# Adaptive-modulation projection recast on PE column tiles with a folding matmul, and the LRU gate square moved to another engine

A Trainium2 kernel in Tile, reviewed for correctness before it was run.

## The reference

~~~python
import math
import jax, jax.numpy as jnp
from jax import lax
import numpy as np
D_MODEL = 1024
BATCH = 1
SEQ = 256
DEPTH = 2
DEC_BATCH = 1
DEC_SEQ = 1024
PAST_LEN = 512
GRID_W = 64
HEAD_DIM = 64
N_Q_HEADS = 8
N_KV_HEADS = 2
Q_PER_KV = N_Q_HEADS // N_KV_HEADS
ATTN_W = N_Q_HEADS * HEAD_DIM
KV_W = N_KV_HEADS * HEAD_DIM
Q_BLOCK = 128
ROPE_THETA = 10000.0
ATTN_SCALE = HEAD_DIM ** -0.5
HY_W = 512
HY_SHORT = 3
HY_BANDS = 16
HY_EMB = 2 * HY_BANDS + 1
HY_FH = 64
HY_DECAY_MIN = math.log(100.0) / 1.5
HY_DECAY_MAX = math.log(100.0) / 0.3
LRU_W = 512
LRU_BLOCKS = 8
LRU_BS = LRU_W // LRU_BLOCKS
LRU_CONV = 4
LRU_C = 8.0
D_MIX = ATTN_W + HY_W + LRU_W
PROJ_SIZES = (ATTN_W, KV_W, KV_W, ATTN_W, HY_W, HY_W, HY_W, HY_W, LRU_W, LRU_W)
D_PROJ = sum(PROJ_SIZES)
PROJ_SPLITS = tuple(int(s) for s in np.cumsum(PROJ_SIZES)[:-1])
EPS = 1e-6
F32 = jnp.float32
kernel_name = 'hymba_flow_hybrid_step'
def rmsnorm(x, g):
    xf = x.astype(F32)
    y = xf * lax.rsqrt(jnp.mean(xf * xf, axis=-1, keepdims=True) + EPS)
    return (y * g.astype(F32)).astype(x.dtype)
def dwconv_centred(x, w, b):
    K = w.shape[0]
    L = x.shape[1]
    left = (K - 1) // 2
    xp = jnp.pad(x, ((0, 0), (left, K - 1 - left), (0, 0)))
    y = b
    for j in range(K):
        y = y + xp[:, j:j + L] * w[j]
    return y
def axial_rope(x):
    L = x.shape[1]
    rows = L // GRID_W
    row = jnp.repeat(jnp.arange(rows), GRID_W).astype(F32)
    col = jnp.tile(jnp.arange(GRID_W), rows).astype(F32)
    n_freq = HEAD_DIM // 4
    inv = ROPE_THETA ** (-jnp.arange(n_freq, dtype=F32) / n_freq)
    ang = jnp.concatenate([row[:, None] * inv, col[:, None] * inv], axis=-1)
    cos = jnp.cos(ang)[None, :, None, :]
    sin = jnp.sin(ang)[None, :, None, :]
    xf = x.astype(F32).reshape(x.shape[:-1] + (HEAD_DIM // 2, 2))
    x1, x2 = xf[..., 0], xf[..., 1]
    out = jnp.stack([x1 * cos - x2 * sin, x1 * sin + x2 * cos], axis=-1)
    return out.reshape(x.shape).astype(x.dtype)
def blocked_attention(q, k, v):
    B, Lq, H, Dh = q.shape
    nb = Lq // Q_BLOCK
    qb = q.reshape(B, nb, Q_BLOCK, N_KV_HEADS, Q_PER_KV, Dh).transpose(1, 0, 2, 3, 4, 5)
    def one_block(qblk):
        s = jnp.einsum('bqkgd,bskd->bkgqs', qblk, k).astype(F32) * ATTN_SCALE
        p = jax.nn.softmax(s, axis=-1).astype(v.dtype)
        return jnp.einsum('bkgqs,bskd->bqkgd', p, v)
    o = lax.map(one_block, qb)
    return o.transpose(1, 0, 2, 3, 4, 5).reshape(B, Lq, H * Dh)
def hyena_filter(L, p):
    t = jnp.linspace(0.0, 1.0, L, dtype=F32)[:, None]
    w = 2.0 * math.pi * jnp.arange(L, dtype=F32)[:, None] / L
    f = jnp.linspace(1e-4, HY_BANDS - 1, HY_BANDS, dtype=F32)[None, :]
    feats = jnp.concatenate([t, jnp.cos(f * w), -jnp.sin(f * w)], axis=-1)
    freq = p['hy_filt_freq'].astype(F32)
    hdn = jnp.sin(freq[0] * (feats @ p['hy_filt_w1'].astype(F32) + p['hy_filt_b1'].astype(F32)))
    hdn = jnp.sin(freq[1] * (hdn @ p['hy_filt_w2'].astype(F32) + p['hy_filt_b2'].astype(F32)))
    h = (hdn @ p['hy_filt_w3'].astype(F32)) * jnp.exp(-t * p['hy_filt_decay'].astype(F32))
    h_fwd, h_bwd = h[:, :HY_W], h[:, HY_W:]
    filt = jnp.concatenate([h_fwd, jnp.zeros((1, HY_W), F32), h_bwd[:0:-1]], axis=0)
    return filt / jnp.sum(jnp.abs(filt), axis=0, keepdims=True)
def long_conv(z, filt, bias):
    L = z.shape[1]
    zf = z.astype(F32)
    y = jnp.fft.irfft(jnp.fft.rfft(zf, n=2 * L, axis=1) * jnp.fft.rfft(filt, n=2 * L, axis=0)[None],
                      n=2 * L, axis=1)[:, :L]
    return (y + zf * bias.astype(F32)).astype(z.dtype)
def _lin_combine(e1, e2):
    a1, b1 = e1
    a2, b2 = e2
    return a1 * a2, a2 * b1 + b2
def rg_lru(xc, wa, ba, wx, bx, lam, h0, reverse):
    B, L, W = xc.shape
    xf = xc.astype(F32)
    xb = xf.reshape(B, L, LRU_BLOCKS, LRU_BS)
    r = jax.nn.sigmoid(jnp.einsum('blnc,ncd->blnd', xb, wa.astype(F32)).reshape(B, L, W) + ba.astype(F32))
    i = jax.nn.sigmoid(jnp.einsum('blnc,ncd->blnd', xb, wx.astype(F32)).reshape(B, L, W) + bx.astype(F32))
    log_a = -LRU_C * r * jax.nn.softplus(-lam.astype(F32))
    a = jnp.exp(log_a)
    b = jnp.sqrt(-jnp.expm1(2.0 * log_a)) * (i * xf)
    if reverse:
        a, b = a[:, ::-1], b[:, ::-1]
    b = b.at[:, 0].add(a[:, 0] * h0.astype(F32))
    _, hs = lax.associative_scan(_lin_combine, (a, b), axis=1)
    h_last = hs[:, -1]
    if reverse:
        hs = hs[:, ::-1]
    return hs, h_last
def mixer_layer(x, cvec, p, ctx_k=None, ctx_v=None, ctx_h=None):
    B, L, _ = x.shape
    latent = ctx_k is not None
    mod = jnp.dot(jax.nn.silu(cvec.astype(F32)), p['w_ada'].astype(F32)) + p['b_ada'].astype(F32)
    shift, scale, gate = jnp.split(mod[:, None, :], 3, axis=-1)
    h = (rmsnorm(x, p['norm_g']).astype(F32) * (1.0 + scale) + shift).astype(x.dtype)
    u = jnp.einsum('bld,de->ble', h, p['w_in'])
    q, k, v, g_attn, hy_x0, hy_x1, hy_v, g_hy, lru_x, g_lru = jnp.split(u, PROJ_SPLITS, axis=-1)
    q = rmsnorm(q.reshape(B, L, N_Q_HEADS, HEAD_DIM), p['q_norm_g'])
    k = rmsnorm(k.reshape(B, L, N_KV_HEADS, HEAD_DIM), p['k_norm_g'])
    v = v.reshape(B, L, N_KV_HEADS, HEAD_DIM)
    if latent:
        q = axial_rope(q)
        k_all = jnp.concatenate([ctx_k.astype(k.dtype), axial_rope(k)], axis=1)
        v_all = jnp.concatenate([ctx_v.astype(v.dtype), v], axis=1)
    else:
        k_all, v_all = k, v
    y_attn = blocked_attention(q, k_all, v_all)
    hz = dwconv_centred(jnp.concatenate([hy_x0, hy_x1, hy_v], axis=-1), p['hy_short_w'], p['hy_short_b'])
    x0, x1, hv = jnp.split(hz, 3, axis=-1)
    y_hy = x0 * long_conv(x1 * hv, hyena_filter(L, p), p['hy_bias'])
    xc = dwconv_centred(lru_x, p['lru_conv_w'], p['lru_conv_b'])
    h0 = ctx_h if latent else jnp.zeros((B, 2, LRU_W), F32)
    y_f, h_f = rg_lru(xc, p['lru_wa'][0], p['lru_ba'][0], p['lru_wx'][0], p['lru_bx'][0],
                      p['lru_lambda'][0], h0[:, 0], False)
    y_b, h_b = rg_lru(xc, p['lru_wa'][1], p['lru_ba'][1], p['lru_wx'][1], p['lru_bx'][1],
                      p['lru_lambda'][1], h0[:, 1], True)
    y_lru = (y_f + y_b).astype(x.dtype)
    mix = jnp.concatenate([y_attn * jax.nn.silu(g_attn), y_hy * jax.nn.silu(g_hy),
                           y_lru * jax.nn.silu(g_lru)], axis=-1)
    out = jnp.einsum('ble,ed->bld', mix, p['w_out'])
    x_new = (x.astype(F32) + gate * out.astype(F32)).astype(x.dtype)
    return x_new, k, v, jnp.stack([h_f, h_b], axis=1).astype(x.dtype)
def setup_inputs(seed: int = 0) -> dict:
    key = jax.random.key(seed)
    ks = iter(jax.random.split(key, 48))
    def nrm(shape, s):
        return jax.random.normal(next(ks), shape, F32) * s
    a_c = jax.random.uniform(next(ks), (DEPTH, 2, LRU_W), F32, 0.9, 0.999)
    sig = a_c ** (1.0 / LRU_C)
    return {
        'x_prompt': nrm((BATCH, SEQ, D_MODEL), 1.0),
        'x_sample': nrm((DEC_BATCH, DEC_SEQ, D_MODEL), 1.0),
        'cache_k': nrm((DEC_BATCH, DEPTH, PAST_LEN, N_KV_HEADS, HEAD_DIM), 1.0),
        'cache_v': nrm((DEC_BATCH, DEPTH, PAST_LEN, N_KV_HEADS, HEAD_DIM), 1.0),
        'state_lru': nrm((DEC_BATCH, DEPTH, 2, LRU_W), 0.5),
        'c': nrm((DEC_BATCH, D_MODEL), 1.0),
        'c_ctx': nrm((D_MODEL,), 1.0),
        'norm_g': 1.0 + nrm((DEPTH, D_MODEL), 0.02),
        'w_ada': nrm((DEPTH, D_MODEL, 3 * D_MODEL), D_MODEL ** -0.5),
        'b_ada': nrm((DEPTH, 3 * D_MODEL), 0.02),
        'w_in': nrm((DEPTH, D_MODEL, D_PROJ), D_MODEL ** -0.5),
        'q_norm_g': 1.0 + nrm((DEPTH, HEAD_DIM), 0.02),
        'k_norm_g': 1.0 + nrm((DEPTH, HEAD_DIM), 0.02),
        'hy_short_w': nrm((DEPTH, HY_SHORT, 3 * HY_W), HY_SHORT ** -0.5),
        'hy_short_b': nrm((DEPTH, 3 * HY_W), 0.02),
        'hy_filt_w1': nrm((DEPTH, HY_EMB, HY_FH), HY_EMB ** -0.5),
        'hy_filt_b1': nrm((DEPTH, HY_FH), 0.02),
        'hy_filt_w2': nrm((DEPTH, HY_FH, HY_FH), HY_FH ** -0.5),
        'hy_filt_b2': nrm((DEPTH, HY_FH), 0.02),
        'hy_filt_w3': nrm((DEPTH, HY_FH, 2 * HY_W), HY_FH ** -0.5),
        'hy_filt_freq': 1.0 + nrm((DEPTH, 2, HY_FH), 0.02),
        'hy_filt_decay': jax.random.uniform(next(ks), (DEPTH, 2 * HY_W), F32, HY_DECAY_MIN, HY_DECAY_MAX),
        'hy_bias': nrm((DEPTH, HY_W), 0.1),
        'lru_conv_w': nrm((DEPTH, LRU_CONV, LRU_W), LRU_CONV ** -0.5),
        'lru_conv_b': nrm((DEPTH, LRU_W), 0.02),
        'lru_wa': nrm((DEPTH, 2, LRU_BLOCKS, LRU_BS, LRU_BS), LRU_BS ** -0.5),
        'lru_ba': nrm((DEPTH, 2, LRU_W), 0.02),
        'lru_wx': nrm((DEPTH, 2, LRU_BLOCKS, LRU_BS, LRU_BS), LRU_BS ** -0.5),
        'lru_bx': nrm((DEPTH, 2, LRU_W), 0.02),
        'lru_lambda': jnp.log(sig) - jnp.log1p(-sig),
        'w_out': nrm((DEPTH, D_MIX, D_MODEL), D_MIX ** -0.5),
        'final_g': 1.0 + nrm((D_MODEL,), 0.02),
    }
def reference(x_prompt, x_sample, cache_k, cache_v, state_lru, c, c_ctx, norm_g, w_ada, b_ada, w_in,
              q_norm_g, k_norm_g, hy_short_w, hy_short_b, hy_filt_w1, hy_filt_b1, hy_filt_w2, hy_filt_b2,
              hy_filt_w3, hy_filt_freq, hy_filt_decay, hy_bias, lru_conv_w, lru_conv_b, lru_wa, lru_ba,
              lru_wx, lru_bx, lru_lambda, w_out, final_g):
    def layer_params(l):
        return {
            'norm_g': norm_g[l], 'w_ada': w_ada[l], 'b_ada': b_ada[l], 'w_in': w_in[l],
            'q_norm_g': q_norm_g[l], 'k_norm_g': k_norm_g[l],
            'hy_short_w': hy_short_w[l], 'hy_short_b': hy_short_b[l],
            'hy_filt_w1': hy_filt_w1[l], 'hy_filt_b1': hy_filt_b1[l],
            'hy_filt_w2': hy_filt_w2[l], 'hy_filt_b2': hy_filt_b2[l],
            'hy_filt_w3': hy_filt_w3[l], 'hy_filt_freq': hy_filt_freq[l],
            'hy_filt_decay': hy_filt_decay[l], 'hy_bias': hy_bias[l],
            'lru_conv_w': lru_conv_w[l], 'lru_conv_b': lru_conv_b[l],
            'lru_wa': lru_wa[l], 'lru_ba': lru_ba[l], 'lru_wx': lru_wx[l], 'lru_bx': lru_bx[l],
            'lru_lambda': lru_lambda[l], 'w_out': w_out[l],
        }
    y_p = x_prompt
    k_list, v_list, h_list = [], [], []
    for l in range(DEPTH):
        y_p, k_l, v_l, h_l = mixer_layer(y_p, c_ctx[None, :], layer_params(l))
        k_list.append(k_l)
        v_list.append(v_l)
        h_list.append(h_l)
    y_prompt = rmsnorm(y_p, final_g)
    new_k = jnp.stack(k_list, axis=1)
    new_v = jnp.stack(v_list, axis=1)
    new_lru = jnp.stack(h_list, axis=1)
    y_s = x_sample
    for l in range(DEPTH):
        y_s, _, _, _ = mixer_layer(y_s, c, layer_params(l), cache_k[:, l], cache_v[:, l], state_lru[:, l])
    y_sample = rmsnorm(y_s, final_g)
    return (y_prompt, y_sample, new_k, new_v, new_lru)
_drawn_inputs = setup_inputs
def setup_inputs(seed=0):
    import zlib
    import numpy as np
    out = dict(_drawn_inputs(seed))
    spreads = {}
    factors = {'cache_k': 8.0,
     'cache_v': 8.0,
     'q_norm_g': 8.0,
     'k_norm_g': 2.815,
     'hy_short_b': 8.0,
     'hy_filt_b1': 8.0,
     'hy_filt_b2': 8.0,
     'hy_filt_freq': 8.0,
     'lru_ba': 8.0,
     'lru_bx': 7.445,
     'final_g': 8.236,
     'hy_filt_decay': 3.4}
    for name, (base, spread) in spreads.items():
        noise = np.random.default_rng([zlib.crc32(name.encode()), seed]).standard_normal(out[name].shape)
        drawn = base * np.exp(spread * noise) if base else spread * noise
        out[name] = __import__('jax').numpy.asarray(drawn.astype(out[name].dtype))
    for name, factor in factors.items():
        out[name] = (out[name] * factor).astype(out[name].dtype)
    return out
~~~

## The kernel before

This version passed the check below.

Parts that the change does not touch are left out, as marked.

~~~python
import math
from contextlib import ExitStack
import numpy as np
import concourse.bass as bass
import concourse.tile as tile
from concourse import mybir
from concourse._compat import with_exitstack
F32 = mybir.dt.float32
F16 = mybir.dt.float16
AF = mybir.ActivationFunctionType
ALU = mybir.AluOpType
AX = mybir.AxisListType
ADD, SUB, MUL, MAX, MIN = ALU.add, ALU.subtract, ALU.mult, ALU.max, ALU.min
P = 128
DEPTH = 2
D = 1024
NL = 1024
NP = 256
T = NL + NP
PAST = 512
NK = PAST + NL + NP
GAP = 1026
W5 = 1288
CH = ((0, 512), (512, 512), (1024, 256))
KT = 8
NMIX = 12
SW = 256.0
SH = 16.0
SZ = 4.0
SY = 16.0
SF = 512.0
ISU = 1.0 / (SW * SH)
EPS = 1e-6
MAGIC = 12582912.0
MSC = 16.0
PSH = 8.0 * 12.0 * math.log(2.0)
TWO_PI_HI = 6.28125
TWO_PI_LO = 2.0 * math.pi - 6.28125
C45 = math.cos(math.pi / 4)
K1 = math.cos(math.pi / 8)
K3 = math.cos(3 * math.pi / 8)
TILES = (["k", "v"] + [f"q{h}{g}" for g in range(2) for h in "ab"] + [f"ga{i}" for i in range(4)]
         + [f"hy{n}{i}" for n in "0123" for i in range(4)] + [f"lx{i}" for i in range(4)]
         + [f"gl{i}" for i in range(4)])
TIDX = {n: i for i, n in enumerate(TILES)}
PRM = {}
BUFS = {"h": 8, "f": 4, "a": 8, "y": 8, "by": 6, "ld": 4, "bn": 4, "ba": 3, "wr": 4, "wh": 10, "acc": 2, "s": 2, "o": 2, "m": 2}
R_FS = 2.004
# ... lines 49 to 51 left out
R_FM = (5.06, 3.8)
R_L = (8.461, 15.631)
R_L3 = (1.423, 0.991)
R_A = 2.4
R_A0 = 0.456
R_A1 = 0.222
N_G, LAST = (4, 4), (2, 8)
EVERY = (5, 5)
FM = (1, 1)
EARLY = (28, 0)
PTAG = {"acc": "acc", "nacc": 3, "s": "s", "ns": 2, "o": "o", "no": 1, "m": "m", "nm": 2}
BM, VEARLY = 1, True
ORD = "cwwwwxwxwxwxwxwxwxwxwwwww"
AF0 = 0
QE = "G"
BE = "VVVVVVGGGV"
XL = "V"
CE = "V"
YE = "V"
GE = "V"
ME = "G"
LE = "VVV"
UE = "V"
TE = "VVVVVVVVVVVVV"
FE = "VGVVVGVG"
NE = "AVV"
HE = "A"
HLO = ((3,), (0,))
HFIRST = (0, 3, 6)
WENG = {"l": "V", "h": "V", "k": "V", "v": "V", "q": "G", "g": "V", "o": "V"}
SOON, SOON_RATE, SOON_FROM = ((2,), (1, 2)), 0.71, 4
SPLIT = "AG", "AG", "AV", "AG", "AG", "AV"
def _prm(name, n):
    PRM[name] = (sum(v[1] for v in PRM.values()), n)
for _n, _c in (("norm_g", 8), ("b_ada", 24), ("qga", 1), ("qgb", 1), ("kg", 1), ("sw", 36), ("sb", 12),
               ("hb", 4), ("lw", 16), ("lb", 4), ("ba", 8), ("bx", 8), ("lam", 8), ("h0", 8), ("final", 8)):
    _prm(_n, _c)
NPRM = sum(v[1] for v in PRM.values())
@with_exitstack
def hybrid_step(ctx, tc, xT, cT, w_ada, w_in, w_out, prm, fpk, w1, w2, w3, decay, ck, cv, wlru,
# ... lines 92 to 94 left out
    cp = ctx.enter_context(tc.tile_pool(name="cp", bufs=1))
    sp = ctx.enter_context(tc.tile_pool(name="sp", bufs=1))
    wp = ctx.enter_context(tc.tile_pool(name="wp", bufs=2))
    sm = ctx.enter_context(tc.tile_pool(name="sm", bufs=2))
    ps = ctx.enter_context(tc.tile_pool(name="ps", bufs=2, space=bass.MemoryType.PSUM))
    dr = ctx.enter_context(tc.tile_pool(name="dr", bufs=1, space=bass.MemoryType.DRAM))
    V, A, G, PE = nc.vector, nc.scalar, nc.gpsimd, nc.tensor
    uid = [0]
    ENG = {"V": V, "G": G}
# ... lines 104 to 106 left out
    def S(tag, shape=(P, W5), dt=F32):
        return sp.tile(list(shape), dt, tag=tag, name=nm(tag), bufs=BUFS[tag])
# ... lines 109 to 112 left out
    def PS(tag, shape=(P, 512)):
        tag = PTAG[tag]
        return ps.tile(list(shape), F32, tag=tag, name=nm(tag), bufs=PTAG["n" + tag])
# ... lines 116 to 138 left out
    def const(name, shape, src, dt=F32):
        t = cp.tile(list(shape), dt, name=name)
        load(t, src)
        return t
    eps_t = cp.tile([P, 1], F32, name="eps_t")
    V.memset(eps_t, EPS)
    lr_sp = cp.tile([P, DEPTH, 2, 8], F32, name="lr_sp")
    Hd = dr.tile([DEPTH, P, 2560], F16, name="Hd")
    modv = cp.tile([P, DEPTH, 24, 2], F32, name="modv")
    sh_t = cp.tile([P, DEPTH, 8, 2], F32, name="sh_t")
    sc_t = cp.tile([P, DEPTH, 8, 2], F32, name="sc_t")
    gt_t = cp.tile([P, DEPTH, 8, 2], F32, name="gt_t")
    fin_t = cp.tile([P, 8], F32, name="fin_t")
    hba = cp.tile([P, DEPTH, 16], F32, name="hba")
    Hl = dr.tile([DEPTH, 2, 8, P, 2, 256], F32, name="Hl")
    Hp = dr.tile([DEPTH, 2, 2, P, 2, 256], F32, name="Hp")
    Xs = dr.tile([KT, P, T], F32, name="Xs")
    Xp = dr.tile([KT, P, T], F32, name="Xp")
    Qd = dr.tile([2, 2, 2, P, T], F16, name="Qd")
    Md = dr.tile([8, P, 2, T], F16, name="Md")
    k1 = [cp.tile([P, NK], F16, name=f"k1{g}") for g in range(2)]
    k2 = [cp.tile([P, NK], F16, name=f"k2{g}") for g in range(2)]
    va = [cp.tile([P, NK // P, 2, 65], F16, name=f"va{g}") for g in range(2)]
# ... lines 162 to 165 left out
    def pv(l, name, i=0):
        o, n = PRM[name]
        return pr[:, l, o + i:o + i + 1]
    def pvs(l, name):
        o, n = PRM[name]
        return pr[:, l, o:o + n]
    def small_params():
        V.tensor_scalar(fin_t, pvs(0, "final"), -0.5, None, MUL)
        for l in range(DEPTH):
            o = PRM["qga"][0]
            V.tensor_scalar(pr[:, l, o:o + 3], pr[:, l, o:o + 3], -0.5, None, MUL)
            V.tensor_scalar(hba[:, l, :], pr[:, l, PRM["ba"][0]:PRM["ba"][0] + 16], 0.5, None, MUL)
            e = sm.tile([P, 8], F32, name=nm("e"), tag="e0")
            y = sm.tile([P, 8], F32, name=nm("y"), tag="e1")
            y2 = sm.tile([P, 8], F32, name=nm("y2"), tag="e2")
            z = sm.tile([P, 8], F32, name=nm("z"), tag="e3")
# ... lines 182 to 207 left out
    def filter_hidden(keep, w1_t, w2_t, ft):
        fbias = sm.tile([P, 8], F32, name="fbias", tag="e0")[:, 0:2]
        tt(fbias, fp[:, 0:2], fp[:, 2:4], MUL)
        ts = [Y().rearrange("p a b -> p (a b)") for _ in range(5)]
        rhs = [ft[c // 2][:33, 512 * (c % 2):512 * (c % 2) + 512] for c in range(5)]
        for st, wt in ((0, w1_t), (1, w2_t)):
            for c, t in enumerate(ts):
                y, k = t[:, :512], t[:, 512:1024]
                p = PS("m")
                PE.matmul(p, wt, rhs[c], start=True, stop=True)
                act(y, p, AF.Identity, scale=fp[:, 2 + st:3 + st], bias=fbias[:, st:st + 1])
                G.tensor_scalar(k, y, 1.0 / (2.0 * math.pi), MAGIC, MUL, ADD)
                G.tensor_scalar(k, k, 1.0, -MAGIC, MUL, ADD)
            for c, t in enumerate(ts):
# ... lines 222 to 303 left out
    def spectrum3(hl, a, b, q, src):
# ... lines 305 to 307 left out
        m = (0, 1, 2, 3) if q == 0 else (0, 1, 1, 2)
        x = PS("m", (P, 2, 256))
        for o in range(2):
            for k, (c, g) in enumerate(((m[2 * o], a), (m[2 * o + 1], b))):
                for j, (y, z) in enumerate(((0, 0), (0, 1), (1, 0))):
                    PE.matmul(x[:, o], cn[:, y, c], hl[:, z, g], start=(k == 0 and j == 0), stop=(k == 1 and j == 2))
        return x
    def filter_spectra(l):
        rows = slice(64 * l, 64 * l + 64)
        for hf in range(2):
# ... lines 318 to 327 left out
            for kind in (1, 0):
                nb = (16, 4)[kind]
                base = (0, 2048)[kind]
                F = [Y() for _ in range(nb // 4)]
                for b4 in range(nb // 4):
                    E = Y()
                    hd = B("ld", (P, 512), F16)
                    load(hd, Hd[l, :, base + 512 * b4:base + 512 * b4 + 512])
                    for j4 in range(4):
                        j = 4 * b4 + j4
                        bw = int(j >= nb // 2)
                        if j4 % 2 == 0:
                            p = PS("m", (P, 2, 256))
                        for x in range(2):
                            PE.matmul(p[:, j4 % 2], hd[:, P * j4:P * j4 + P], w3_t[:, x, bw],
                                      start=(x == 0), stop=(x == 1))
                        act(E[:, j4], dec[:, bw], AF.Exp, scale=ngt[:, 16 * kind + j:16 * kind + j + 1])
# ... lines 345 to 353 left out
                        ac = E
                    else:
                        tt(ac, ac, E, ADD, G)
                tt(ac[:, 0:2], ac[:, 0:2], ac[:, 2:4], ADD, ENG[FE[0]])
                tt(ac[:, 0], ac[:, 0], ac[:, 1], ADD, ENG[FE[1]])
                p = PS("m")
                PE.matmul(p[:, :256], ones, ac[:, 0], start=True, stop=True)
                norm = B("ld")
                rn, lag = norm[:, :256], norm[0:1, 256:]
                load(lag, hbias[:, l, 256 * hf:256 * hf + 256])
                V.reciprocal(rn, p[:, :256])
                V.tensor_scalar(lag, lag, SF, None, MUL)
                for i, f in enumerate(F):
                    tt(f, f, rn[:, None].to_broadcast([P, 4, 256]), MUL, ENG[FE[4 + i]])
                    yield
                tt(F[0][0:1, 0], F[0][0:1, 0], lag, ADD)
                if kind == 0:
                    u = [Y(), Y()]
                    for i in range(2):
                        tt(u[i], F[i], F[2 + i], ADD, ENG[FE[2]])
                        tt(F[2 + i], F[i], F[2 + i], SUB, ENG[FE[3]])
                    yield
                    gs = pairs16(u, F[2:], split4)
                else:
                    u, w = Y(), F[0]
                    tt(u[:, 0:2], w[:, 0:2], w[:, 2:4], ADD)
                    tt(w[:, 2:4], w[:, 0:2], w[:, 2:4], SUB)
                    tt(w[:, 0], u[:, 0], u[:, 1], ADD)
                    tt(w[:, 1], u[:, 0], u[:, 1], SUB)
                    w = split4(w)
                    gs = ((0, w, 0, 1), (1, w, 2, 3))
                for step in gs:
                    if step is None:
                        yield
                        continue
                    q, g, a, b = step
                    x = spectrum3(g, a, b, q, (fhl, fhp)[kind])
                    h = B("by", (P, 2, 256))
                    sc = SZ * SY / SF / (NL, NP)[kind]
                    if HE == "A":
                        act(h, x, AF.Copy, scale=sc)
                    else:
                        V.tensor_scalar(h, x, sc, None, MUL)
                    load((Hl, Hp)[kind][l, hf, q], h)
                    yield
    silu_c = cp.tile([P, KT, 2], F32, name="silu_c")
    def ada():
        sc = silu_c
        th = sm.tile([P, KT, 2], F32, name="th_c")
        act(th, cT_t, AF.Tanh, scale=0.5)
        V.tensor_scalar(th, th, 0.5, 0.5, MUL, ADD)
        tt(sc, th, cT_t, MUL)
        for o in (0, 8):
            p = [PS("m" if o else "s") for _ in range(2)]
            for k in range(KT):
                wt = wa[o + k]
                for i, pi in enumerate(p):
                    PE.matmul(pi[:2], sc[:, k], wt[:, 512 * i:512 * i + 512], start=(k == 0), stop=(k == KT - 1))
            for i, pi in enumerate(p):
                row = B("ba")
                V.tensor_copy(row[:2, :512], pi[:2])
                pt = PS("o")
                for j in range(4):
                    PE.transpose(pt[:, 2 * j:2 * j + 2], row[:2, P * j:P * j + P], ident[:2, :2])
                q = o + 4 * i
                b = pr[:, 0, PRM["b_ada"][0] + q:PRM["b_ada"][0] + q + 4]
                tt(modv[:, 0, q:q + 4], pt[:, :8].rearrange("p (a b) -> p a b", b=2),
                   b[:, :, None].to_broadcast([P, 4, 2]), ADD)
            if o:
                ada_in(0)
            yield
    def ada_rest(l, o0=0):
        for o in range(o0, 24, 4):
            p = PS("s")
            for k0 in range(0, KT, 4):
                raws = []
                for k in range(k0, k0 + 4):
                    raws.append(B("bn"))
                    load(raws[-1], w_ada[l, k, :, P * o:P * o + 512])
                yield
                for k, raw in enumerate(raws, k0):
                    PE.matmul(p[:2], silu_c[:, k], raw, start=(k == 0), stop=(k == KT - 1))
                yield
            row = B("bn")
            V.tensor_copy(row[:2, :512], p[:2])
            yield
            pt = PS("s")
            for j in range(4):
                PE.transpose(pt[:, 2 * j:2 * j + 2], row[:2, P * j:P * j + P], ident[:2, :2])
            b = pr[:, l, PRM["b_ada"][0] + o:PRM["b_ada"][0] + o + 4]
            tt(modv[:, l, o:o + 4], pt[:, :8].rearrange("p (a b) -> p a b", b=2),
               b[:, :, None].to_broadcast([P, 4, 2]), ADD)
            if o == 12:
                ada_in(l)
            yield
        V.tensor_scalar(gt_t[:, l], modv[:, l, 16:24], 1.0 / SW, None, MUL)
    def ada_in(l):
        V.tensor_scalar(sh_t[:, l], modv[:, l, 0:8], SH, None, MUL)
        g = pvs(l, "norm_g")
        V.tensor_scalar(sc_t[:, l], modv[:, l, 8:16], 1.0, -0.5 * SH, ADD, MUL)
        tt(sc_t[:, l], sc_t[:, l], g[:, :, None].to_broadcast([P, 8, 2]), MUL)
    def rstd_m2(out, ss, n):
        rstd_newton(out, ss, n, rstd_start(ss, n))
    def rstd_start(ss, n):
        t = B("bn")[:, :ss.shape[-1]]
        act(t, ss, AF.Abs_reciprocal_sqrt, scale=1.0 / n, bias=eps_t)
        return t
    def rstd_newton(out, ss, n, t):
        y = B("bn")[:, :ss.shape[-1]]
        if NE[0] == "A":
            act(y, ss, AF.Identity, scale=1.0 / n, bias=eps_t)
        else:
            V.tensor_scalar(y, ss, 1.0 / n, EPS, MUL, ADD)
        tt(y, y, t, MUL, ENG[NE[1]])
        tt(y, y, t, MUL, ENG[NE[2]])
        stt(out, y, -3.0, t, ADD, MUL)
    class Squares:
        def __init__(self):
            self.acc = {c0: B("by") for c0, n in CH}
        def at(self, c0, n):
            return self.acc[c0][:, :n]
        def add(self, i, x, c0, n, eng):
            d = self.at(c0, n)
            if i == 0:
                act(d, x, AF.Square)
            else:
                sq = B("bn")[:, :n]
                act(sq, x, AF.Square)
                tt(d, d, sq, ADD, eng)
        def rstd(self, c0, n):
            p = PS("m")
            PE.matmul(p[:, :n], ones, self.at(c0, n), start=True, stop=True)
            r = B("bn")
            rstd_m2(r[:, :n], p[:, :n], D)
            return r[:, :n]
    class FirstSquares:
        def __init__(self):
            self.acc, self.even = {c0: PS("acc") for c0, n in CH}, {}
        def add(self, i, x, c0, n):
            sq = B("bn" if i % 2 else "by")[:, :n]
            act(sq, x, AF.Square)
            if i % 2 == 0:
                self.even[c0] = sq
            else:
                tt(sq, sq, self.even[c0], ADD, G if c0 == 512 else V)
                PE.matmul(self.acc[c0][:, :n], ones, sq, start=(i == 1), stop=(i == KT - 1))
        def rstd(self):
            r, t = {}, {}
# ... lines 502 to 507 left out
    def h_tiles():
        return [S("h", (P, 2, W5), F16) for _ in range(KT)]
    def make_h(l, h, xs, c0, n, r=None):
        s = 0 if c0 < NL else 1
        for i in range(KT):
            x = xs[i][:, c0:c0 + n]
            hi, lo = h[i][:, 0, c0:c0 + n], h[i][:, 1, c0:c0 + n]
# ... lines 515 to 527 left out
    def split_w(src, eng):
        raw = wp.tile([P, 512], F32, tag="wr", name=nm("wr"), bufs=BUFS["wr"])
        load(raw, src)
        hi = wp.tile([P, 512], F16, tag="wh", name=nm("wh"), bufs=BUFS["wh"])
        lo = wp.tile([P, 512], F16, tag="wl", name=nm("wl"), bufs=BUFS["wh"])
        if eng == "V":
            act(hi, raw, AF.Copy, scale=SW)
            stt(lo, raw, SW, hi, MUL, SUB)
        else:
            G.tensor_scalar(raw, raw, SW, 0.0, MUL, ADD)
            act(hi, raw, AF.Copy)
            tt(lo, raw, hi, SUB, G)
        return hi, lo
    def groups(l, part):
# ... lines 542 to 544 left out
    class Weights:
        def __init__(self):
            self.todo, self.done, self.live = [], {}, []
            for l in range(DEPTH):
# ... lines 549 to 552 left out
                names += [f"ga{i}" for i in range(4)]
                names += [f"{x}{d}" for x in "ur" for d in range(KT)]
                self.todo += [(l, n) for n in names]
            self.cap = BUFS["wh"]
# ... lines 557 to 577 left out
    W = Weights()
    def proj(w, h, c0, n):
        acc = PS("acc")
        for k in range(KT):
            for j, (wi, x) in enumerate(((0, 0), (0, 1), (1, 0))):
                PE.matmul(acc[:, :n], w[k // 4][wi][:, P * (k % 4):P * (k % 4) + P], h[k][:, x, c0:c0 + n],
                          start=(k == 0 and j == 0), stop=(k == KT - 1 and j == 2))
        return acc[:, :n]
    def inproj_steps(l, name, h, evac):
# ... lines 587 to 609 left out
    GS = 0.5 * ISU
# ... lines 611 to 617 left out
    def park(i, m):
        for c0, n in CH:
            t = B("ba", (P, 2, 512), F16)
            act(t[:, 0, :n], m[:, c0:c0 + n], AF.Copy)
            tt(t[:, 1, :n], m[:, c0:c0 + n], t[:, 0, :n], SUB, G)
# ... lines 623 to 636 left out
                a = proj(wg, h, c0, n)
                if c0 == NL:
                    W.free(l, f"gl{i}")
                eg(c0, n, a)
                yield
            return
        for c0, n in CH:
            prep(c0, n)
            a = proj(wu, h, c0, n)
            if c0 == NL:
                W.free(l, f"lx{i}")
            eu(c0, n, a)
            yield
            a = proj(wg, h, c0, n)
            if c0 == NL:
                W.free(l, f"gl{i}")
            eg(c0, n, a)
            yield
    def lru_post(l, i, out):
        u, gate = out[i]
        xc = conv(u, [pv(l, "lw", 4 * i + j) for j in range(4)], pv(l, "lb", i))
        wr, wt = B("ld", (P, 4, P)), B("ld", (P, 2, 4, P), F16)
        load(wr, wlru[l, i])
        act(wt[:, 0], wr, AF.Copy, scale=SW)
        stt(wt[:, 1], wr, SW, wt[:, 0], MUL, SUB)
        x2 = S("a", (P, 2, W5), F16)
        act(x2[:, 0, :T], xc[:, :T], AF.Copy)
        tt(x2[:, 1, :T], xc[:, :T], x2[:, 0, :T], SUB, ENG[XL])
        yield
        st = []
        for d in range(2):
            ta, ti = S("a"), S("a")
            for c0, n in CH:
                for z, dst, bo_ in ((0, ta, 4 * d + i), (1, ti, 8 + 4 * d + i)):
                    p = PS("s")
                    for j, (a, b) in enumerate(((0, 0), (0, 1), (1, 0))):
                        PE.matmul(p[:, :n], wt[:, a, 2 * d + z], x2[:, b, c0:c0 + n], start=(j == 0), stop=(j == 2))
                    act(dst[:, c0:c0 + n], p[:, :n], AF.Tanh, scale=0.5 / SW, bias=hba[:, l, bo_:bo_ + 1])
                yield
            s_, n_ = lr_sp[:, l, 0, 4 * d + i:4 * d + i + 1], lr_sp[:, l, 1, 4 * d + i:4 * d + i + 1]
            a = S("a")
            act(a[:, :T], ta[:, :T], AF.Exp, scale=s_, bias=s_)
            act(ta[:, :T], ta[:, :T], AF.Tanh, scale=n_, bias=n_)
            stt(ti[:, :T], ti[:, :T], 1.0, xc[:, :T], ADD, MUL)
            a2 = S("a")
            tt(a2[:, :T], a[:, :T], a[:, :T], MUL, G)
            stt(ta[:, :T], a2[:, :T], 1.0, ta[:, :T], ADD, MUL)
            st.append((a, ta, ti))
            yield
        for d, (a, ta, ti) in enumerate(st):
            act(ta[:, :T], ta[:, :T], AF.Sqrt, scale=0.25)
        ys = []
        for d, (a, ta, ti) in enumerate(st):
            tt(ti[:, :T], ti[:, :T], ta[:, :T], MUL, ENG[LE[d]])
            h0 = pv(l, "h0", 4 * d + i)
            L, Q = slice(0, NL), slice(NL, T)
            if d:
                L, Q = slice(NL - 1, None, -1), slice(T - 1, NL - 1, -1)
            V.tensor_tensor_scan(ta[:, L], a[:, L], ti[:, L], h0, MUL, ADD)
            V.tensor_tensor_scan(ta[:, Q], a[:, Q], ti[:, Q], 0.0, MUL, ADD)
            e = NL if d else T - 1
            load(newh[l, d, i], ta[:, e:e + 1])
            ys.append(ta)
            yield
        m = ys[0]
        tt(m[:, :T], ys[0][:, :T], ys[1][:, :T], ADD, ENG[LE[2]])
        stt(m[:, :T], m[:, :T], GS, gate[:, :T], MUL, MUL)
        yield
        park(4 + i, m)
        yield
    def hyena_in(l, hf, h, out):
        zs, xg = [], []
        for i in (2 * hf, 2 * hf + 1):
            us, cs = {}, {}
            for n in (2, 1, 0):
                us[n] = S("f")
                yield from inproj_steps(l, f"hy{n}{i}", h, padded(us[n]))
            for n in (2, 1, 0):
                cs[n] = conv(us[n], [pv(l, "sw", 12 * j + 4 * n + i) for j in range(3)], pv(l, "sb", 4 * n + i))
                if n == 1:
                    tt(cs[1][:, :T], cs[1][:, :T], cs[2][:, :T], MUL)
            gate = S("f")
            yield from inproj_steps(l, f"hy3{i}", h, gated(gate))
            stt(cs[0][:, :T], cs[0][:, :T], GS / SY, gate[:, :T], MUL, MUL)
            zs.append(cs[1])
            xg.append(cs[0])
        out.append((zs, xg))
    def hyena_post(l, hf, out):
        zs, xg = out[hf]
        zt = [Y() for _ in range(3)]
        for j in range(10):
            if j % 2 == 0:
                p = PS("m", (P, 2, 256))
            for i in range(2):
                PE.transpose(p[:, j % 2, P * i:P * i + P], zs[i][:, P * j:P * j + P], ident)
            if j % 2:
                act(zt[j // 4][:, j % 4 - 1:j % 4 + 1], p, AF.Copy, scale=1.0 / SZ)
# ... lines 734 to 736 left out
        for kind in (1, 0):
# ... lines 738 to 761 left out
            def back(q, yh, iv):
                vp = PS("m", (P, 2, 256))
                for i in range(2):
                    for o in range(2):
                        for j, (a, b) in enumerate(((0, 0), (0, 1), (1, 0))):
                            PE.matmul(vp[:, i], yh[:, a, o, P * i:P * i + P], iv[:, b, o],
                                      start=(o == 0 and j == 0), stop=(o == 1 and j == 2))
                if pos_k[q] // 2 not in vv:
# ... lines 770 to 772 left out
            for step in gs:
                if step is None:
                    yield
                    continue
                q, g, a, b = step
                if VEARLY and pos_k[q] // 2 not in vv:
# ... lines 779 to 822 left out
            if kind == 1:
# ... lines 824 to 826 left out
                for i in range(2):
                    tt(ys[i][:, NL:NL + P], t[:, 0, i], C(1)[:, i], ADD, ENG[TE[1]])
                    tt(ys[i][:, NL + P:T], t[:, 1, i], Sn(1)[:, i], ADD, ENG[TE[1]])
                continue
            mk = lambda s: S("y", (P, 4, 2, P))
            t = mk("it")
# ... lines 833 to 895 left out
    def ropes(c0, n):
        t = [B("ba") for _ in range(2)]
        for i in range(2):
            load(t[i][:, :n], rope[:, i, c0:c0 + n])
        return t[0][:, :n], t[1][:, :n]
    def head_rstd(srcs, kind, n):
        p = PS("s")
        for i, t in enumerate(srcs):
            sq = B("bn")
            act(sq[:, :n], t, AF.Square)
            PE.matmul(p[:, :n], bo[:, kind], sq[:, :n], start=(i == 0), stop=(i == len(srcs) - 1))
        r = B("bn")
        rstd_m2(r[:, :n], p[:, :n], 64)
        return r[:, :n]
    def kv(l, h):
        wk, wv = W.get(l, "k"), W.get(l, "v")
        def place(kk, c0, n):
            for g in range(2):
                for o in range(2):
# ... lines 915 to 917 left out
                    load(k2[g][32 * o:32 * o + 32, c0:c0 + n], kk[src, 0, :n])
        ckt = B("ba")
        load(ckt, ck[l])
        kc = S("f", (P, 2, PAST), F16)
# ... lines 922 to 924 left out
        for g in range(2):
            cvt = B("ba", (P, 4, 64))
            load(cvt, cv[l, :, :, g])
            act(va[g][:, 0:4, 0, 0:64], cvt, AF.Copy)
            tt(va[g][:, 0:4, 1, 0:64], cvt, va[g][:, 0:4, 0, 0:64], SUB, G)
        for c0, n in CH:
            raw = S("f", (P, 2, 512))
            kk = S("f", (P, 2, 512), F16)
            x = proj(wk, h, c0, n)
            if c0 == NL:
                W.free(l, "k")
            x = raw_chunk(raw[:, 0], x, n)
            yield
            r = head_rstd([x], 1, n)
            stt(x, x, pv(l, "kg"), r, MUL, MUL)
            if c0 < NL:
                sw = B("bn")
                load(sw[0:64, :n], x[64:128])
                load(sw[64:128, :n], x[0:64])
# ... lines 944 to 953 left out
            if c0 == NL:
                W.free(l, "v")
            v = raw_chunk(raw[:, 1], v, n)
            yield
            if c0 >= NL:
                load(newv[l], v)
            p = PS("o", (P, 4, 2, 64))
            m = n // P
            for j in range(m):
                PE.transpose(p[:, j], v[:, P * j:P * j + P], ident)
            s0 = (PAST + c0) // P
            for g in range(2):
# ... lines 966 to 968 left out
    def queries(l, g, h):
        wa, wb = W.get(l, f"qa{g}"), W.get(l, f"qb{g}")
        for c0, n in CH:
            raw, pq = S("f", (P, 2, 512)), S("f", (P, 2, 2, 512), F16)
            a = proj(wa, h, c0, n)
            if c0 == NL:
                W.free(l, f"qa{g}")
            a = raw_chunk(raw[:, 0], a, n)
            yield
            b = proj(wb, h, c0, n)
            if c0 == NL:
                W.free(l, f"qb{g}")
            b = raw_chunk(raw[:, 1], b, n)
            yield
            r = head_rstd([a, b], 0, n)
            stt(a, a, pv(l, "qga"), r, MUL, MUL)
            stt(b, b, pv(l, "qgb"), r, MUL, MUL)
            if c0 < NL:
                cos, sin = ropes(c0, n)
                t0, t1 = B("bn")[:, :n], B("bn")[:, :n]
                tt(t0, b, sin, MUL)
                tt(t1, a, sin, MUL, ENG[QE])
# ... lines 991 to 1018 left out
    def q_maxima(pair, q, tag="m"):
        q["q"] = q_head(pair)
        mxl = sm.tile([P, 16, 3], F32, tag="mxl", name=nm("mxl"))
        m = sm.tile([P, 20], F32, tag="mm", name=nm("mm"))
# ... lines 1023 to 1026 left out
    def q_max(st, i, tag="m"):
# ... lines 1028 to 1030 left out
        if qt < 8:
            for c in range(3):
                p = PS(tag)
                PE.matmul(p, lhs, k1[g][:, 512 * c:512 * c + 512], start=True, stop=True)
                V.tensor_reduce(mxl[:, 8 * e + qt, c:c + 1], p, AX.X, MAX)
                yield
        else:
            p = PS(tag)
            PE.matmul(p[:, :NP], lhs, k1[g][:, PAST + NL:NK], start=True, stop=True)
            o = 16 + 2 * e + qt - 8
            V.tensor_reduce(m[:, o:o + 1], p[:, :NP], AX.X, MAX)
            yield
    def q_finish(mxl, m):
        V.tensor_reduce(m[:, 0:16], mxl, AX.X, MAX)
        p = PS("o")
        PE.transpose(p[:20, :P], m, ident)
        mt = sm.tile([20, P], F16, tag="mt", name=nm("mt"))
        V.tensor_scalar(mt, p[:20, :P], -1.0 / MSC, PSH / MSC, MUL, ADD)
        return mt
    def scores(st, e, c0, tick):
# ... lines 1051 to 1054 left out
        for s2 in range(0, ns, 2):
            p = PS("acc" if s2 % 4 else "s", (P, 2, 256))
            for j in range(2):
                kc = slice(P * (s0 + s2 + j), P * (s0 + s2 + j) + P)
                PE.matmul(p[:, j], k1[g][:, kc], q1[:, e, qs], start=True, stop=False)
                PE.matmul(p[:, j], k2[g][:65, kc], q2[:65, e, qs], start=False, stop=True)
            if s2 % 4 == 0:
                pt = S("y", (P, 2, 4, 256), F16)
                pts.append(pt)
            x = B("by", (P, 2, 256))
            k = s2 % 4
            hi = pt[:, 0, k:k + 2]
            act(x, p, AF.Exp, scale=0.125)
            how = SPLIT[s2 // 2]
# ... lines 1069 to 1072 left out
            else:
                G.tensor_scalar(hi, x, 1.0, 0.0, MUL, ADD)
            tt(pt[:, 1, k:k + 2], x, hi, SUB, V if how[1] == "V" else G)
            tick()
        return pts
    def values(st, e, c0, pts, ob):
        g = st[0]
        s0, ns = (0, 12) if c0 < NL else (12, 2)
        o = PS("o", (P, 2, 2, 65))
        for qt in range(2):
            for s in range(ns):
                p = pts[s // 4][:, :, s % 4, P * qt:P * qt + P]
                PE.matmul(o[:, qt], p[:, 0], va[g][:, s0 + s], start=(s == 0), stop=False)
                PE.matmul(o[:, qt, 0], p[:, 1], va[g][:, s0 + s, 0], start=False, stop=(s == ns - 1))
        ri = sm.tile([P, 2, 1], F32, tag="ri", name=nm("ri"))
        r = ob[:, :, e]
        V.reciprocal(ri, o[:, :, 0, 64:65])
        V.tensor_copy(r, o[:, :, 0, 0:64])
        tt(r, r, o[:, :, 1, 0:64], ADD)
        tt(r, r, ri.to_broadcast([P, 2, 64]), MUL, ENG[UE])
    def emit_out(ob, gate, c0, mix):
        p = PS("o")
        for qt in range(2):
            PE.transpose(p[:, P * qt:P * qt + P], ob[:, qt].rearrange("p a b -> p (a b)"), ident)
        g = gate[:, c0:c0 + 256]
        stt(g, p[:, :256], GS, g, MUL, MUL)
# ... lines 1099 to 1116 left out
    def attention(l, h, st, gates, fill, every, sooner=None):
# ... lines 1118 to 1130 left out
        for n, (pair, c0, e) in enumerate(units):
# ... lines 1132 to 1143 left out
            if e == 0:
                ob = B("ba", (P, 2, 2, 64))
            if prev is not None:
                values(*prev[0])
# ... lines 1148 to 1160 left out
    def out_acc(w, mix, ks, c0, n):
        acc = PS("acc")
        for i, k in enumerate(ks):
            hi, lo = w[i // 4]
            cs = slice(P * (k % 4), P * (k % 4) + P)
            for j, (wt, x) in enumerate(((hi, 0), (hi, 1), (lo, 0))):
                PE.matmul(acc[:, :n], wt[:, cs], mix[k][:, x, c0:c0 + n],
                          start=(i == 0 and j == 0), stop=(i == len(ks) - 1 and j == 2))
        return acc[:, :n]
    def soon(l, parked):
        for d in range(KT):
            w = W.get(l, f"u{d}")
            for c0, n in CH:
# ... lines 1174 to 1182 left out
    def outproj(l, mix, xn, sq, rs, ahead):
        for ds in [(d,) for d in range(KT - LAST[l])] + [tuple(range(KT - LAST[l], KT))]:
            if len(ds) > 1:
                drain(ahead)
            xo = {d: S("f" if d < 4 else "a") for d in ds}
            xn += xo.values()
            for c0, n in CH:
                for d in ds:
                    name = f"r{d}"
                    w = W.get(l, name)
                    xi = B("ld" if l else "ba")[:, :n]
                    load(xi, Xp[d, :, c0:c0 + n])
                    acc = out_acc(w, mix, tiles_of(l, "r"), c0, n)
# ... lines 1196 to 1205 left out
                    yield
                if ds[-1] == KT - 1:
                    rs[c0] = sq.rstd(c0, n)
                    if c0 == CH[1][0]:
# ... lines 1210 to 1213 left out
    def through(l, c0, n, xs, r):
        s = 0 if c0 < NL else 1
        for i in range(KT):
            x = xs[i][:, c0:c0 + n]
            if l + 1 < DEPTH:
# ... lines 1219 to 1227 left out
    fp = const("fp", [P, 4], fpk)
    cT_t = const("cT", [P, KT, 2], cT)
    hid, hin = [], hidden_load()
    xs, wa = [], []
    for c in ORD:
        if c == "x":
# ... lines 1234 to 1236 left out
        elif c == "c":
            ident = const("ident", [P, P], ident_in)
            pr = const("pr", [P, DEPTH, NPRM], prm)
            ones = const("ones", [P, P], ones_h)
        else:
            i = len(wa)
            t = S("h")
            load(t[:, :1024], w_ada[0, i % 8, :, 1024 * (i // 8):1024 * (i // 8) + 1024])
            wa.append(t)
    bo = const("bo", [P, 2, P], bones)
    ngt = const("ngt", [P, 20], negt)
    sg = const("sg", [P, 1], sgn)
    sq, rs = FirstSquares(), {}
    for i in range(KT):
        for c0, n in CH:
            sq.add(i, xs[i][:, c0:c0 + n], c0, n)
# ... lines 1253 to 1318 left out
def _dft(Q):
    N, hq = 128 * Q, Q // 2
    p, r, r6 = np.arange(128.0)[:, None], np.arange(128.0)[None, :], np.arange(64.0)[None, :]
    fw, iv = np.zeros((hq, 128, 4, 128)), np.zeros((hq, 128, 2, 256))
    a0, a8 = 2 * np.pi * p * (Q * r6) / N, 2 * np.pi * p * (hq + Q * r6) / N
    alt = np.cos(np.pi * np.arange(128))
    fw[0, :, 0, :64], fw[0, :, 1, 64:] = np.cos(a0), np.cos(a8)
    fw[0, :, 2, :64], fw[0, :, 3, 64:] = -np.sin(a0), -np.sin(a8)
# ... lines 1327 to 1331 left out
    for q in range(1, hq):
        a = 2 * np.pi * p * (q + Q * r) / N
        fw[q, :, 0], fw[q, :, 1], fw[q, :, 2] = np.cos(a), -np.sin(a), -np.cos(a)
        iv[q, :, 0] = np.concatenate([np.cos(a.T), -np.sin(a.T)], 1)
# ... lines 1336 to 1340 left out
def _feats(L):
    f32 = np.float32
    t = np.linspace(0.0, 1.0, L, dtype=f32)
    w = (f32(2.0 * math.pi) * np.arange(L, dtype=f32)) / f32(L)
    f = np.linspace(1e-4, 15, 16, dtype=f32)
    ang = (f[None, :] * w[:, None]).astype(f32).astype(np.float64)
# ... lines 1347 to 1349 left out
def _layout(I):
# ... lines 1351 to 1373 left out
    def put(l, name, v):
        s, n = PRM[name]
        pk[:, l, s:s + n] = v
    col = lambda v, n: v.reshape(n, 128).T
    for l in range(DEPTH):
        put(l, "norm_g", col(a["norm_g"][l], 8))
        put(l, "b_ada", col(a["b_ada"][l], 24))
        put(l, "qga", np.tile(a["q_norm_g"][l][0::2], 4)[:, None])
        put(l, "qgb", np.tile(a["q_norm_g"][l][1::2], 4)[:, None])
# ... lines 1383 to 1424 left out
    o["rope"] = np.tile(cs, (4, 1, 1))
# ... lines 1426 to 1433 left out
_ARGS = ["xT", "cT", "w_ada", "w_in", "w_out", "prm", "fpk", "w1", "w2", "w3", "decay", "ck", "cv", "wlru",
         "feats", "negt", "rope", "sgn", "ones_h", "hbias", "bones", "ident_in", "fhl", "fhp", "ivl", "ivp"]
_OUTS = [("yT", (8, 128, T)), ("newk", (DEPTH, 128, NP)), ("newv", (DEPTH, 128, NP)), ("newh", (DEPTH, 2, 4, 128, 1))]
def kernel(**inputs):
# ... lines 1438 to 1442 left out
    for name in _ARGS:
        v = np.ascontiguousarray(lay[name])
        arrays[f"in_{name}"] = v
        args.append(nc.dram_tensor(f"in_{name}", v.shape, mybir.dt.from_np(v.dtype), kind="ExternalInput").ap())
    for name, shape in _OUTS:
        args.append(nc.dram_tensor(f"out_{name}", shape, F32, kind="ExternalOutput").ap())
# ... lines 1449 to 1458 left out
~~~

## The change

The modulation GEMV uses only two stationary columns, so most of the PE array is idle. The change pads `silu_c` to 32 columns and sends four K-tiles at a time to four column tiles, so their partial sums land in the four partition quadrants of one PSUM bank. Matmuls against `pick`, a 0/1 matrix derived from `ident`, then add the quadrants and transpose the row, replacing the separate transposes. The square of `a` in the LRU path also moves from GpSimd to the Scalar engine to even out the load.

~~~diff
--- before.py
+++ after.py
@@ -395,31 +395,38 @@
                     else:
                         V.tensor_scalar(h, x, sc, None, MUL)
                     load((Hl, Hp)[kind][l, hf, q], h)
                     yield
-    silu_c = cp.tile([P, KT, 2], F32, name="silu_c")
+    silu_c = cp.tile([P, KT, 32], F32, name="silu_c")
+    pick = cp.tile([P, 2], F32, name="pick")
+    def ada_row(p, row, pt, l, q):
+        V.tensor_copy(row, p)
+        for j in range(4):
+            PE.matmul(pt[:, 2 * j:2 * j + 2], row[:, P * j:P * j + P], pick, start=True, stop=True)
+        b = pr[:, l, PRM["b_ada"][0] + q:PRM["b_ada"][0] + q + 4]
+        tt(modv[:, l, q:q + 4], pt[:, :8].rearrange("p (a b) -> p a b", b=2),
+           b[:, :, None].to_broadcast([P, 4, 2]), ADD)
+    def ada_mm(p, w, k):
+        j = 32 * (k % 4)
+        PE.matmul(p[j:j + 32], silu_c[:, k], w, start=(k < 4), stop=(k >= KT - 4), tile_position=(0, j))
     def ada():
-        sc = silu_c
+        sc = silu_c[:, :, 0:2]
+        V.memset(silu_c, 0.0)
+        V.tensor_reduce(pick, ident.rearrange("p (j b) -> p b j", j=4)[:, 0:2], AX.X, ADD)
         th = sm.tile([P, KT, 2], F32, name="th_c")
         act(th, cT_t, AF.Tanh, scale=0.5)
         V.tensor_scalar(th, th, 0.5, 0.5, MUL, ADD)
         tt(sc, th, cT_t, MUL)
         for o in (0, 8):
             p = [PS("m" if o else "s") for _ in range(2)]
             for k in range(KT):
-                wt = wa[o + k]
+                if k % 4 < 3:
+                    continue
                 for i, pi in enumerate(p):
-                    PE.matmul(pi[:2], sc[:, k], wt[:, 512 * i:512 * i + 512], start=(k == 0), stop=(k == KT - 1))
+                    for k4 in range(k - 3, k + 1):
+                        ada_mm(pi, wa[o + k4][:, 512 * i:512 * i + 512], k4)
             for i, pi in enumerate(p):
-                row = B("ba")
-                V.tensor_copy(row[:2, :512], pi[:2])
-                pt = PS("o")
-                for j in range(4):
-                    PE.transpose(pt[:, 2 * j:2 * j + 2], row[:2, P * j:P * j + P], ident[:2, :2])
-                q = o + 4 * i
-                b = pr[:, 0, PRM["b_ada"][0] + q:PRM["b_ada"][0] + q + 4]
-                tt(modv[:, 0, q:q + 4], pt[:, :8].rearrange("p (a b) -> p a b", b=2),
-                   b[:, :, None].to_broadcast([P, 4, 2]), ADD)
+                ada_row(pi, B("ba")[:, :512], PS("o"), 0, o + 4 * i)
             if o:
                 ada_in(0)
             yield
     def ada_rest(l, o0=0):
@@ -431,19 +438,11 @@
                     raws.append(B("bn"))
                     load(raws[-1], w_ada[l, k, :, P * o:P * o + 512])
                 yield
                 for k, raw in enumerate(raws, k0):
-                    PE.matmul(p[:2], silu_c[:, k], raw, start=(k == 0), stop=(k == KT - 1))
+                    ada_mm(p, raw, k)
                 yield
-            row = B("bn")
-            V.tensor_copy(row[:2, :512], p[:2])
-            yield
-            pt = PS("s")
-            for j in range(4):
-                PE.transpose(pt[:, 2 * j:2 * j + 2], row[:2, P * j:P * j + P], ident[:2, :2])
-            b = pr[:, l, PRM["b_ada"][0] + o:PRM["b_ada"][0] + o + 4]
-            tt(modv[:, l, o:o + 4], pt[:, :8].rearrange("p (a b) -> p a b", b=2),
-               b[:, :, None].to_broadcast([P, 4, 2]), ADD)
+            ada_row(p, B("bn"), PS("s"), l, o)
             if o == 12:
                 ada_in(l)
             yield
         V.tensor_scalar(gt_t[:, l], modv[:, l, 16:24], 1.0 / SW, None, MUL)
@@ -678,9 +677,9 @@
             act(a[:, :T], ta[:, :T], AF.Exp, scale=s_, bias=s_)
             act(ta[:, :T], ta[:, :T], AF.Tanh, scale=n_, bias=n_)
             stt(ti[:, :T], ti[:, :T], 1.0, xc[:, :T], ADD, MUL)
             a2 = S("a")
-            tt(a2[:, :T], a[:, :T], a[:, :T], MUL, G)
+            act(a2[:, :T], a[:, :T], AF.Square)
             stt(ta[:, :T], a2[:, :T], 1.0, ta[:, :T], ADD, MUL)
             st.append((a, ta, ti))
             yield
         for d, (a, ta, ti) in enumerate(st):
~~~

## The check

The check is the build for the chip, then a run in the instruction-level simulator with its race detector on. The run must end, and the outputs must be finite and agree with the reference within bounds. The ways it can end:

A. it passes
B. a data race: two accesses to the same memory (SBUF, PSUM or DRAM) that nothing orders, a PSUM bank conflict among them
C. a semaphore race: a wait that different increments can meet, or an increment or clear that is not ordered with a wait and can change what the wait sees
D. deadlock or hang: instructions wait on each other for ever, whether the build finds the cycle, the simulator stops, or the run times out
E. NaN or inf turns up in an output or on the way
F. wrong values: finite, but they differ from the reference by more than the check allows
G. a read of memory that was never written or still holds another tile's data, or an access out of bounds
H. the build refuses the kernel: no space, an operand or instruction that the hardware rules do not allow, or a check of the builder such as low-precision accumulation
I. the chip stops the program with an error

## The review, before the run

**Quadrant accumulation.** `ada_mm` writes `p[j:j + 32]` with `j = 32 * (k % 4)`. `start=(k < 4)` and `stop=(k >= KT - 4)` give two matmuls per quadrant, k and k+4. Four groups are therefore open in one 2 KiB bank. By the Trainium skill's PSUM page, a start clears written-bits only over the bank times the quadrants it writes. The start for k=1 thus leaves partitions 0–31 alone, and k=4 adds as intended. A whole-bank clear would lose k=0..2. The visible kernel has no earlier case of groups open together in one bank.

**Tile legality.** K=128 starts at partition 0, M=32, N=512 fp32 fills one bank, and `tile_position=(0, j)` equals the output's start partition. The skill's tensor-engine page allows starts at 0/32/64/96. fp32 operands on a column tile have no precedent here.

**Uninitialised reads.** `V.tensor_copy(row, p)` now reads all 128 partitions. M is a full 32, so every row is written. `V.memset(silu_c, 0.0)` precedes `tt(sc, th, cT_t, MUL)`, so columns 2–31 are zero and rows 2–31 of each quadrant are finite zeros.

**Folding.** The rearrange gives `[P, 32, 4]`, the slice `[P, 2, 4]`, and the reduce over j gives `pick[p, b] = 1` where p % 32 == b. This matches partitions j and j+1 holding the two conditions. The reduce has the form of `V.tensor_reduce(m[:, 0:16], mxl, AX.X, MAX)`. `row[:, P*j:P*j+P]` as stationary against `pick` gives `[128, 2]` in the old transpose layout, so the bias add is unchanged. Four successive starts in `pt`'s bank clear bits, not data, as `spectrum3` already relies on.

**Weight indices.** `k % 4 < 3: continue` leaves k=3 and k=7, so k4 covers 0–3 and 4–7. `wa[o + k4]` and the 512-column halves are as before.

**Slots in `ada`.** Sixteen `wa` tiles share eight "h" slots. In code order the first release now comes after matmuls on `wa[0..3]`. In `ORD` those precede the ninth weight, the first load that waits for a release, and `wa[4..7]` precede it too. No new cycle appears. Two "s" or two "m" banks hold the pair, and `pt` takes the single "o" bank in turn.

**Slots in `ada_rest`.** `p` holds one of two "s" banks; the copy frees it and `pt` can use the other. Four `raws` fill all four "bn" slots across a yield, as before. Each block of four columns now yields five times instead of six, so interleaving with other generators shifts. If `head_rstd` were traced between the first four loads and their matmuls, its "bn" tile would wait on the raws while its "s" tile stood ahead of `p`. That hazard existed before, but its alignment changes and the driver is not shown. Earlier tracing of `modv` and `gt_t` is itself safe.

**SBUF space.** Assuming 2 KiB for the default `B` tile and 4 KiB for `Y`, the visible tags come to about 199,296 bytes in the rotating pools, 26,240 in `cp` and 1,536 in `sm`. That is about 227,072 of 229,376 per partition. The change adds 960 for `silu_c` and about 32 for `pick`, leaving roughly 1.3 KB for the descriptor carveout and whatever else is not shown. The old total already exceeds 208 KiB, so the descriptor carveout cannot be fully reserved.

**LRU square.** `act(a2[:, :T], a[:, :T], AF.Square)` keeps the same tiles and dependencies, and `FirstSquares` uses the same form. Its rounding is harmless.

**Races and numerics.** All PSUM writers are PE. The Vector copy depends on all eight matmuls through the tile, and the following matmuls depend on `row`. Regrouping the fp32 sum is benign.

**Least trust.** The column-tiled `PE.matmul` in `ada_mm`, both for builder acceptance and for quadrant written-bits. Next come the SBUF margin and the shifted yields.

A 64%, B 2%, C 1%, D 8%, E 1%, F 7%, G 3%, H 13%, I 1%.

Forecast: A.

## The result

The version passed the check. It also gave the right result on a Trainium2 chip.

## Which parts matter

Each of these was run through the same check:

- the change without its part at lines 409 to 421 (from `wt = wa[o + k]`) of the kernel before: passed the check
- the change without its part at lines 435 to 445 (from `PE.matmul(p[:2], silu_c[:, k], raw, start=(k == 0), stop=(k == KT - 1)`) of the kernel before: was refused by the build ("AssertionError: matmul output partition dimension mismatch: expected 32 (lhsT free dimension), but got 2 /   line 1457, in kernel: hybrid_step(tc, *args) /   line 1286, in hybrid_step: weave(lru_in(l, i, h, out), (post, R_L[l]), (fs, R_FS), (mod, R_A0))")

## Why

**Four groups in one bank.** `ada_mm` sends K-tile k to `p[j:j + 32]` with `j = 32 * (k % 4)`. Each quadrant gets exactly two matmuls, k and k+4. `start=(k < 4)` opens every quadrant once, and `stop=(k >= KT - 4)` closes it with the second matmul.

The Trainium skill's page on PSUM states that on trn2 such a start clears written-bits over the bank and only the quadrants written, so the start for k=1 cannot disturb partitions 0–31. Keeping the old `start=(k == 0)` would have left the other three quadrants unopened, and their first matmuls would have added to old data wherever a written-bit was still set (not run).

**Rows that mean nothing.** `V.tensor_copy(row, p)` reads all 128 partitions, but only two rows per quadrant carry data. The other thirty are safe because the stationary operand is 32 columns wide and `V.memset(silu_c, 0.0)` precedes `tt(sc, th, cT_t, MUL)`, whose output `sc` aliases columns 0 and 1.

Without the memset, columns 2–31 would be memory never written, which the simulator fills with NaN. The zeros in `pick` would not mask that (not run).

**Folding.** `pick[p, b]` sums `ident[p, 32*j + b]` over j, so it is 1 exactly where p % 32 equals b. A matmul with a 128-column slice of `row` as stationary therefore adds rows b, 32+b, 64+b and 96+b and delivers a `[128, 2]` block. That is the layout the old transposes gave, so the bias add is unchanged. Grouping the rearrange as `(b j)` would have picked the wrong rows (not run).

**Order and slots.** The copy reads what all eight matmuls wrote to `p`, and the four folding matmuls read `row`. In `ada_rest`, in code order, the last four `raws` are loaded, their matmuls run, and `row` is written. `row` may wait for a "bn" slot on those earlier matmuls, which do not wait for `row`; other generators also take "bn" tiles at the yields, and their order is not shown. `pt` can take the second "s" bank, or the first once the copy has read `p`.

In `ada`, the matmuls now run in batches of four. In code order the first release of an "h" slot comes after matmuls on `wa[0]` to `wa[3]`, and in `ORD` these precede the ninth weight. In the code shown, that ninth weight is the first load that needs a released "h" slot; the lines that load `xs` are left out.

**What the runs decide.** With the part of `ada` from `wt = wa[o + k]` left in its old form, the check still passes. The two-column `sc` and the transposes there coexist with the widened `silu_c`, and the new path in `ada_rest` holds without the new one in `ada`.

With the whole change to `ada_rest` (lines 435 to 445) left out, the build refuses: "expected 32 (lhsT free dimension), but got 2". The old line takes `silu_c[:, k]`, now 32 wide, into `p[:2]`. This shows that widening `silu_c` and changing its consumer in `ada_rest` must go together. It says nothing against the new code.

**Not settled.** The LRU square on the Scalar engine was not run apart from the rest; it keeps the same tiles and operands. The weave order is mostly left out. The quoted trace shows only one line of it, where `mod` is woven with `lru_in`, `post` and `fs`. The pass shows that the shifted yields and the SBUF total were acceptable, but not with how much margin.

## On a chip

The whole version also gave the right result on a Trainium2 chip, so correctness is not left open for the run shown. The quadrant-wise clearing it relies on is behaviour measured on trn2; whether the column tiles or the moved square save time is shown by nothing here.

## The review in hindsight

The forecast was right. The deciding step was to count two matmuls per quadrant and set this against the reach of a start: "The start for k=1 thus leaves partitions 0–31 alone, and k=4 adds as intended." The check that all 32 rows of each quadrant are written with finite values closed the other new danger, the full-height copy.

The largest doubt, 13% on a build refusal, rested on column-tiled fp32 operands having no precedent in the visible code and on an SBUF sum. The pass answers both. The sum was built on assumed default sizes for `B` and `Y`, which the review stated, so its remainder of about 1.3 KB, from which the descriptor carveout still has to come, remains an estimate.

The review did not say that the widened `silu_c` ties the declaration to `ada_rest`, while `ada` keeps a two-column view through `sc`. The run with the change to `ada_rest` left out showed that coupling. This is an omission about partial edits and did not bear on the forecast.

## What to carry to other kernels

When several accumulation groups share one PSUM bank on trn2, list the matmuls per 32-partition quadrant and check that each quadrant has its own start and that no later start touches it while its sum is open. When a copy is widened to all partitions, check that every row was written and is finite, padding included. When a stationary operand is widened, visit every matmul that takes it: the output's partition count must equal the free dimension of the slice it takes. Here the build refused the consumer that still paired the whole widened slice with a two-row output, while the old form in `ada`, which takes a two-column view, passed.
